# Opening of the kernel: gain packed with the first input pair, three halved weight units, warm-up matmuls on `mean_w`

A Trainium2 kernel in raw Bass, reviewed for correctness before it was run.

## The reference

~~~python
import jax, jax.numpy as jnp
from jax import lax
import numpy as np
D_MODEL = 2048
BATCH = 1
SEQ = 256
DEPTH = 2
N_MIXERS = 2
EPS = 1e-6
CHUNK = 128
GMLP_WIDTH = D_MODEL
GMLP_GROUP = 128
GMLP_GROUPS = GMLP_WIDTH // GMLP_GROUP
HEAD_DIM = 128
HEADS_PER_GROUP = D_MODEL // 256
DILATION_CONFIGS = ((128, 1), (512, 4), (2048, 16))
N_DIL = len(DILATION_CONFIGS)
ATTN_WIDTH = HEADS_PER_GROUP * HEAD_DIM
QKV_WIDTH = 3 * N_DIL * ATTN_WIDTH
ROT_DIM = HEAD_DIM // 4
ROPE_THETA = 500000.0
FFN_DIM = 5632
CONV_WIDTH = 3
kernel_name = "hybrid_gmlp_dilated_attn_convffn"
def rms_norm(x, g):
    xf = x.astype(jnp.float32)
    y = xf * lax.rsqrt(jnp.mean(xf * xf, axis=-1, keepdims=True) + EPS)
    return (y * g.astype(jnp.float32)).astype(x.dtype)
def layer_norm(x, g, b):
    xf = x.astype(jnp.float32)
    mu = jnp.mean(xf, axis=-1, keepdims=True)
    xc = xf - mu
    var = jnp.mean(xc * xc, axis=-1, keepdims=True)
    y = xc * lax.rsqrt(var + EPS) * g.astype(jnp.float32) + b.astype(jnp.float32)
    return y.astype(x.dtype)
def rotary_tables(seq):
    pos = jnp.arange(seq, dtype=jnp.float32)
    inv = jnp.float32(ROPE_THETA) ** (-jnp.arange(0, ROT_DIM, 2, dtype=jnp.float32) / ROT_DIM)
    ang = pos[:, None] * inv[None, :]
    return jnp.cos(ang), jnp.sin(ang)
def apply_partial_rope(t, cos, sin):
    half = ROT_DIM // 2
    c = cos[None, :, None, None, :].astype(t.dtype)
    s = sin[None, :, None, None, :].astype(t.dtype)
    t1 = t[..., :half]
    t2 = t[..., half:ROT_DIM]
    return jnp.concatenate([t1 * c - t2 * s, t1 * s + t2 * c, t[..., ROT_DIM:]], axis=-1)
def gmlp_chunk_mixer(h, w_in, ln_g, ln_b, w_s, b_s, w_out):
    B, S, _ = h.shape
    z = jax.nn.gelu(h @ w_in)
    u, v = jnp.split(z, 2, axis=-1)
    v = layer_norm(v, ln_g, ln_b)
    vc = v.reshape(B, S // CHUNK, CHUNK, GMLP_GROUPS, GMLP_GROUP)
    causal = jnp.tril(jnp.ones((CHUNK, CHUNK), dtype=bool))
    ws = jnp.where(causal[None], w_s, 0).astype(v.dtype)
    mixed = jnp.einsum('gts,bnsgc->bntgc', ws, vc) + b_s.T[None, None, :, :, None].astype(v.dtype)
    return (u * mixed.reshape(B, S, GMLP_WIDTH)) @ w_out
def dilated_group_attention(q, k, v, window, dilation):
    B, S, H, E = q.shape
    d = dilation
    wb = window // dilation
    L = S // d
    nb = -(-L // wb)
    Lp = nb * wb
    pad_end = ((0, 0), (0, Lp - L), (0, 0), (0, 0), (0, 0))
    pad_front = ((0, 0), (wb, 0), (0, 0), (0, 0), (0, 0))
    def strided(t):
        return jnp.pad(t.reshape(B, L, d, H, E), pad_end)
    def context(t):
        tp = jnp.pad(t, pad_front).reshape(B, nb + 1, wb, d, H, E)
        return jnp.concatenate([tp[:, :-1], tp[:, 1:]], axis=2)
    qb = strided(q).reshape(B, nb, wb, d, H, E)
    kc = context(strided(k))
    vc = context(strided(v))
    s = jnp.einsum('bnqrhe,bnkrhe->bnrhqk', qb, kc).astype(jnp.float32) * (HEAD_DIM ** -0.5)
    qi = jnp.arange(wb)[:, None]
    kj = jnp.arange(2 * wb)[None, :]
    dist = wb + qi - kj
    band = (dist >= 0) & (dist <= wb)
    key_sub = jnp.arange(nb)[:, None] * wb - wb + jnp.arange(2 * wb)[None, :]
    mask = band[None] & (key_sub >= 0)[:, None, :]
    s = jnp.where(mask[None, :, None, None], s, -jnp.inf)
    m = jnp.max(s, axis=-1, keepdims=True)
    p = jnp.exp(s - m)
    den = jnp.sum(p, axis=-1, keepdims=True)
    lse = (m + jnp.log(den))[..., 0]
    o = jnp.einsum('bnrhqk,bnkrhe->bnqrhe', p / den, vc.astype(jnp.float32))
    o = o.reshape(B, Lp, d, H, E)[:, :L].reshape(B, S, H, E)
    lse = jnp.transpose(lse, (0, 1, 4, 2, 3)).reshape(B, Lp, d, H)[:, :L].reshape(B, S, H)
    return o, lse
def dilated_attention_mixer(h, w_qkv, w_o, cos, sin):
    B, S, _ = h.shape
    qkv = (h @ w_qkv).reshape(B, S, 3, N_DIL, HEADS_PER_GROUP, HEAD_DIM)
    q = apply_partial_rope(qkv[:, :, 0], cos, sin)
    k = apply_partial_rope(qkv[:, :, 1], cos, sin)
    v = qkv[:, :, 2]
    outs, lses = [], []
    for g, (window, dilation) in enumerate(DILATION_CONFIGS):
        o_g, l_g = dilated_group_attention(q[:, :, g], k[:, :, g], v[:, :, g], window, dilation)
        outs.append(o_g)
        lses.append(l_g)
    wts = jax.nn.softmax(jnp.stack(lses), axis=0)
    o = jnp.einsum('gbsh,gbshe->bshe', wts, jnp.stack(outs))
    return o.reshape(B, S, ATTN_WIDTH).astype(h.dtype) @ w_o
def conv_ffn(h, w_gate, w_up, conv_w, conv_b, w_down):
    g = h @ w_gate
    g = lax.conv_general_dilated(
        g, conv_w[:, None, :].astype(g.dtype), window_strides=(1,),
        padding=[(CONV_WIDTH - 1, 0)], dimension_numbers=('NWC', 'WIO', 'NWC'),
        feature_group_count=FFN_DIM) + conv_b.astype(g.dtype)
    return (jax.nn.silu(g) * (h @ w_up)) @ w_down
def setup_inputs(seed: int = 0) -> dict:
    key = jax.random.key(seed)
    ks = jax.random.split(key, 24)
    n_a = (DEPTH + 1) // 2
    n_b = DEPTH // 2
    f32 = jnp.float32
    def dense(k, shape, fan_in):
        return jax.random.normal(k, shape, f32) * (fan_in ** -0.5)
    def gain(k, shape):
        return 1.0 + 0.02 * jax.random.normal(k, shape, f32)
    return {
        "x": jax.random.normal(ks[0], (BATCH, SEQ, D_MODEL), f32),
        "a_ln": gain(ks[1], (n_a, D_MODEL)),
        "a_w_in": dense(ks[2], (n_a, D_MODEL, 2 * GMLP_WIDTH), D_MODEL),
        "a_sgu_ln_g": gain(ks[3], (n_a, GMLP_WIDTH)),
        "a_sgu_ln_b": 0.02 * jax.random.normal(ks[4], (n_a, GMLP_WIDTH), f32),
        "a_w_s": dense(ks[5], (n_a, GMLP_GROUPS, CHUNK, CHUNK), CHUNK),
        "a_b_s": gain(ks[6], (n_a, GMLP_GROUPS, CHUNK)),
        "a_w_out": dense(ks[7], (n_a, GMLP_WIDTH, D_MODEL), GMLP_WIDTH),
        "b_ln": gain(ks[8], (n_b, D_MODEL)),
        "b_w_qkv": dense(ks[9], (n_b, D_MODEL, QKV_WIDTH), D_MODEL),
        "b_w_o": dense(ks[10], (n_b, ATTN_WIDTH, D_MODEL), ATTN_WIDTH),
        "ffn_ln": gain(ks[11], (DEPTH, D_MODEL)),
        "ffn_w_gate": dense(ks[12], (DEPTH, D_MODEL, FFN_DIM), D_MODEL),
        "ffn_w_up": dense(ks[13], (DEPTH, D_MODEL, FFN_DIM), D_MODEL),
        "ffn_conv_w": dense(ks[14], (DEPTH, CONV_WIDTH, FFN_DIM), CONV_WIDTH),
        "ffn_conv_b": 0.02 * jax.random.normal(ks[15], (DEPTH, FFN_DIM), f32),
        "ffn_w_down": dense(ks[16], (DEPTH, FFN_DIM, D_MODEL), FFN_DIM),
        "final_ln": gain(ks[17], (D_MODEL,)),
    }
def reference(x, a_ln, a_w_in, a_sgu_ln_g, a_sgu_ln_b, a_w_s, a_b_s, a_w_out,
              b_ln, b_w_qkv, b_w_o, ffn_ln, ffn_w_gate, ffn_w_up, ffn_conv_w,
              ffn_conv_b, ffn_w_down, final_ln):
    cos, sin = rotary_tables(x.shape[1])
    h = x
    for i in range(DEPTH):
        j = i // N_MIXERS
        if i % N_MIXERS == 0:
            h = h + gmlp_chunk_mixer(rms_norm(h, a_ln[j]), a_w_in[j], a_sgu_ln_g[j],
                                     a_sgu_ln_b[j], a_w_s[j], a_b_s[j], a_w_out[j])
        else:
            h = h + dilated_attention_mixer(rms_norm(h, b_ln[j]), b_w_qkv[j], b_w_o[j], cos, sin)
        h = h + conv_ffn(rms_norm(h, ffn_ln[i]), ffn_w_gate[i], ffn_w_up[i],
                         ffn_conv_w[i], ffn_conv_b[i], ffn_w_down[i])
    return rms_norm(h, final_ln)
_drawn_inputs = setup_inputs
def setup_inputs(seed=0):
    import zlib
    import numpy as np
    out = dict(_drawn_inputs(seed))
    spreads = {}
    factors = {'a_ln': 3.035,
     'a_sgu_ln_g': 7.091,
     'a_sgu_ln_b': 6.998,
     'a_b_s': 4.583,
     'b_ln': 8.0,
     'ffn_ln': 3.277,
     'ffn_conv_b': 4.669,
     'final_ln': 2.82}
    for name, (base, spread) in spreads.items():
        noise = np.random.default_rng([zlib.crc32(name.encode()), seed]).standard_normal(out[name].shape)
        drawn = base * np.exp(spread * noise) if base else spread * noise
        out[name] = __import__('jax').numpy.asarray(drawn.astype(out[name].dtype))
    for name, factor in factors.items():
        out[name] = (out[name] * factor).astype(out[name].dtype)
    return out
~~~

## The kernel before

This version passed the check below.

Parts that the change does not touch are left out, as marked.

~~~python
from contextlib import ExitStack
import numpy as np
import concourse.bass as bass
from concourse import mybir
F32 = mybir.dt.float32
F32R = mybir.dt.float32r
BF16 = mybir.dt.bfloat16
U16 = mybir.dt.uint16
ACT = mybir.ActivationFunctionType
ALU = mybir.AluOpType
AX_X = mybir.AxisListType.X
P = 128
S = 256
D = 2048
KT = D // P
FFN = 5632
FB = FFN // P
HEADS = 8
GROUPS = 3
E = 128
CHUNK = 128
EPS = 1e-6
ROT = E // 4
HALF = ROT // 2
THETA = 500000.0
DILATIONS = ((128, 1), (512, 4), (2048, 16))
MASKED = -1e30
UT = 8
RING = 4
AHEAD = 2
UC = UT * P
U_V = 0
U_U = U_V + KT * KT // UT
U_AO = U_U + KT * KT // UT
U_F0 = U_AO + KT * KT // UT
U_D0 = U_F0 + 2 * FB * KT // UT
U_QKV = U_D0 + KT * FB // UT
V_TILES = 4
V_BLOCKS = HEADS * GROUPS // V_TILES
V_UNITS = V_TILES * KT // UT
V_FIRST = V_BLOCKS - 2
QK_BLOCKS = 2 * GROUPS * HEADS // V_TILES
U_HEADS = U_QKV + V_FIRST * V_UNITS
HEAD_STEPS = (QK_BLOCKS + 2) * V_UNITS
U_VLAST = U_HEADS + QK_BLOCKS * V_UNITS
U_WO = U_HEADS + HEAD_STEPS
U_F1 = U_WO + KT * HEADS // UT
U_D1 = U_F1 + 2 * FB * KT // UT
UNITS = U_D1 + KT * FB // UT
P_AO = 0
P_F0 = P_AO + KT // 2
P_D0 = P_F0
P_QKV = P_D0 + KT // 2
P_WO = P_QKV
P_F1 = P_WO + KT // 2
P_D1 = P_F1
X_LOADS = KT // 2
BESIDE = 2
ABREAST = 3
HALVED = 2
SQUARED_EARLY = {4: 0, 5: 1, 8: 2, 10: 3}
SQUARED_AT = {10: (4, 5), 11: (6, 7)}
COLS = 4 * P
BLOCKS = D // COLS
BLOCK_UNITS = KT * 4 // UT
V_ORDER = [(c, n) for n in range(BESIDE) for c in range(ABREAST)] + \
    [(c, n) for c in range(ABREAST) for n in range(BESIDE, BLOCK_UNITS)] + \
    [(c, n) for c in range(ABREAST, BLOCKS) for n in range(BLOCK_UNITS)]
V_DONE = [1 + max(u for u, (b, _) in enumerate(V_ORDER) if b == c) for c in range(BLOCKS)]
X_UNITS = [V_ORDER.index((0, n)) for n in range(BLOCK_UNITS)]
OPENING = X_UNITS[-1] + 1
SKEW = 32
LINE = 256
LAST_UNITS = FB * 4 // UT
ENDING = RING
MIX_AT = {12: 0, 16: 1, 21: 2, 28: 3}
U_GATE_AT = (16, 19, 25, 32)
U_CUT_AT = (17, 21, 26, 32)
U_SET_AT = (21, 25, 30, 36)
AO_SPLIT = ((0, range(6)), (1, range(4)), (0, range(6, 8)), (1, range(4, 8)), (2, range(8)), (3, range(8)))
AO_ORDER = [(c, n) for c, ns in AO_SPLIT for n in ns]
AO_DONE = [1 + max(u for u, (b, _) in enumerate(AO_ORDER) if b == c) for c in range(BLOCKS)]
R_U = 0
R_AO = R_U + BLOCKS
R_D0 = R_AO + BLOCKS
R_QK = R_D0 + BLOCKS
ROW_TURNS = 4 * 16
SET_AFTER = 4
H_CUT_AT = (9, 4, 4, 4)
H_TURN_AT = (11, 6, 6, 6)
H_SET_AT = (20, 18, 18, 18)
F_UNITS = 4 * KT // UT
F_BLOCKS = 2 * FB // 4
F_ORDER = [(0, n) for n in range(6)] + [(1, 0), (1, 1), (0, 6), (0, 7)] + [(1, n) for n in range(2, F_UNITS)]
F_MEAN_AT = 9
F_CUTS = 2 * F_BLOCKS
F_TURNS = 4 * 16
LEAD = F_UNITS + AHEAD + RING
FIRST_TURNS_AT = {4: (0, 0), 5: (0, 1), 6: (1, 0), 7: (1, 1)}
TURNS_AT = {2: (0, 0), 3: (0, 1), 5: (1, 0), 6: (1, 1)}
BY_DMA = HEADS - 2
SCORED_AT = [24 * (n // 2) + (23, 35)[n % 2] for n in range(HEADS - 1)] + [103]
ATTEND_AT = [SCORED_AT[n] + 14 for n in range(BY_DMA - 1)] + [106]
QR_AT = [24 * (n // 2) + (15, 23)[n % 2] for n in range(HEADS)]
VS_AT = [SCORED_AT[n] + 6 for n in range(BY_DMA)] + [106]
P_TURNS = 4 * 16
LOW_LATER = 3
C_BLN = 0
C_FLN = KT
C_CONV = 3 * KT
VECS = C_CONV + 2 * 4 * FB
GAINS = {1: C_FLN, 2: C_BLN, 3: C_FLN + KT}
NORM_PAIRS = KT // 2
def pair_of(j):
    return bass.ds(2 * j, 2)
def one(c):
# ... lines 117 to 121 left out
SC = 2 * Q0
def by_parity(ap):
    return ap.rearrange("p (i r) -> p r i", r=2)
def pieces(ap):
    return ap.rearrange("p (r q i) -> p r q i", r=2, q=2)
def woven(ap):
    return ap.rearrange("p (a b) -> p b a", a=2)
def parities(ap):
    return ap.rearrange("p (r i) -> p r i", r=2)
def trunk(nc, w_stream, x_t, gain_d, vecs_d, ln_row, ws_t, bs_t, mask_d, rope_d, fin_row, out):
    with ExitStack() as ctx:
        def sb(name, shape, dt=F32):
            return ctx.enter_context(nc.sbuf_tensor(name, shape, dt))
        def sem(name):
            return ctx.enter_context(nc.semaphore(name))
        row = 2 * S * 4
        sb("lead", [P, (-(-(-nc.sbuf_base // 64) * 64) % row) // 4])
        raw = [sb(f"raw{i}", [P, UC]) for i in range(RING)]
        w_hi = [sb(f"w_hi{i}", [P, UC + LINE // 4], F32R) for i in range(RING)]
        w_lo = [sb(f"w_lo{i}", [P, UC + LINE // 4], F32R) for i in range(RING)]
        h = sb("h", [P, KT, S])
        x_at = nc.sbuf_base + SKEW
        arena_at = x_at + KT * row
        arena_bytes = FB * row + LINE
        sb("moving", [P, (KT + FB) * 2 * S + (SKEW + LINE) // 4])
        X = nc.alloc_sbuf_tensor_at("X", [P, KT, 2 * S], F32R, offset=x_at)
        assert x_at % row == SKEW and arena_at % row == SKEW
        vecs = sb("vecs", [P, VECS])
        gain = sb("gain", [P, KT])
        tok_std = sb("tok_std", [P, 2])
        tok_rinv = sb("tok_rinv", [P, 2])
        v_rows = sb("v_rows", [P, 2, BLOCKS])
        v_sum = sb("v_sum", [P, 2])
        v_shift = sb("v_shift", [P, 2])
        v_squares = sb("v_squares", [P, 2, 2])
        v_var = sb("v_var", [P, 2])
        v_std = sb("v_std", [P, 2])
        v_rinv = sb("v_rinv", [P, 2])
# ... lines 160 to 178 left out
        rope = sb("rope", [P, 2, 4, HALF])
        def place(name, at, shape, dt=F32):
            assert at + int(np.prod(shape[1:])) * 4 <= arena_bytes
            return nc.alloc_sbuf_tensor_at(name, shape, dt, offset=arena_at + at)
        hid = place("hid", 0, [P, FB, 2 * S], F32R)
        BLK = S * 4
        V = place("V", 0, [P, 2, D])
        U = place("U", KT * BLK, [P, 2, D])
        GX = place("GX", 2 * KT * BLK, [P, KT, 2 * S], F32R)
        at = 4 * KT * BLK
        WS = place("WS", at, [P, KT, P])
        row_feats = [place(f"row_feats{i}", at + (8 + 4 * i) * BLK, [P, 4, S]) for i in range(2)]
        v_junk = place("v_junk", 2 * KT * BLK, [P, D // 2])
        ln_gain = place("ln_gain", 3 * KT * BLK, [P, D])
        ln_bias = place("ln_bias", 3 * KT * BLK + D * 4, [P, D])
        warm_r = place("warm_r", 2 * KT * BLK, [P, 2 * S], F32R)
        warm_b = place("warm_b", 2 * KT * BLK + 2 * BLK, [P, 2 * S], BF16)
        OX = place("OX", 0, [P, HEADS, 2 * S], F32R)
        at = HEADS * 2 * BLK
        QK = [place(f"QK{i}", at + i * 6 * BLK, [P, GROUPS, 2, S]) for i in range(2)]
        at += 12 * BLK
        VA = place("VA", at, [P, 2, HEADS * GROUPS * E])
        at += 2 * HEADS * GROUPS * E * 4
        qk_rows = place("qk_rows", at, [P, 2, COLS])
        at += 4 * BLK
        sm = place("sm", at, [P, SC])
        pt = [place(f"pt{i}", at + (1 + i) * SC * 4, [P, 2, S]) for i in range(2)]
        p_hi = [place(f"p_hi{i}", at + (1 + i) * SC * 4 + 2 * BLK, [P, 2, S], F32R) for i in range(2)]
        mask = place("mask", at + 3 * SC * 4, [P, SC])
        at += 4 * SC * 4
        down_feats = [nc.alloc_sbuf_tensor_at(f"down_feats{i}", [P, 4, S], F32, offset=x_at + (12 + 2 * i) * row)
# ... lines 210 to 214 left out
        QR = [place(f"QR{i}", at + i * 4 * BLK, [P, 2, 2 * S], F32R) for i in range(2)]
# ... lines 216 to 218 left out
        VS = [place(f"VS{i}", at + i * 2 * BLK, [P, 2, 2, E], F32R) for i in range(2)]
        Z = nc.alloc_sbuf_tensor_at("Z", [P, 2, D], F32, offset=x_at)
        y_junk = nc.alloc_sbuf_tensor_at("y_junk", [P, 2, COLS], F32, offset=x_at + 2 * D * 4)
        planes = nc.alloc_sbuf_tensor_at("planes", [P, 2, 4, S], U16, offset=x_at + 2 * D * 4 + 2 * COLS * 4)
        fin_gain = nc.alloc_sbuf_tensor_at("fin_gain", [P, D], F32, offset=x_at + 3 * D * 4)
        acc = [ctx.enter_context(nc.psum_tensor(f"acc{i}", [P, 2, 2 * S], F32)) for i in range(2)]
        sc_ps = ctx.enter_context(nc.psum_tensor("sc_ps", [P, 3, 512], F32))
        sc_flat = sc_ps[:, :, :].rearrange("p b c -> p (b c)")
        misc = ctx.enter_context(nc.psum_tensor("misc", [P, 512], F32))
        v_acc = [acc[0], acc[1], sc_ps, acc[1]]
        mix_banks = [[sc_ps[:, 0, :], sc_ps[:, 1, :]], [sc_ps[:, 2, :], misc[:, :]]]
        out_ps = [sc_ps[:, 2, 0:S], misc[:, 0:S]]
        score_parts = ((0, Q0, 0), (Q0, SC, Q0))
        raw_landed = [sem(f"raw_landed{i}") for i in range(RING)]
        raw_half = [sem(f"raw_half{i}") for i in range(HALVED)]
        hi_half = sem("hi_half")
        lo_half = sem("lo_half")
        gain_landed = sem("gain_landed")
        vecs_landed = sem("vecs_landed")
        ln_landed = sem("ln_landed")
        x_landed = [sem(f"x_landed{i}") for i in range(X_LOADS)]
        ws_landed = sem("ws_landed")
        bs_landed = sem("bs_landed")
        mask_landed = sem("mask_landed")
        rope_landed = sem("rope_landed")
        out_written = sem("out_written")
        hi_ready = sem("hi_ready")
        lo_ready = sem("lo_ready")
        units_done = sem("units_done")
        warm_set = sem("warm_set")
        cleared = sem("cleared")
        ident_set = sem("ident_set")
        ws_masked = sem("ws_masked")
# ... lines 252 to 379 left out
        def turned_of(t, g):
            return p_turns[:, t, P * (2 * g - 1):2 * P * g]
        def token_runs(tile):
            return tile[:, :, :].rearrange("p t (n q) -> p t n q", n=2)
        def sm_plane(r):
# ... lines 385 to 391 left out
        def vec(c):
            return vecs[:, c:c + 1]
        def placed(tiles, slot, u, a=0, b=UC):
            turned = u < U_WO or u >= U_F1
            at = SKEW // 4 if turned else 0
# ... lines 397 to 399 left out
        def pair_tiles(u):
            i = X_UNITS.index(u)
            return 2 * i, 2 * i + 1
        def first_v(h_):
            return VA[:, :, E * GROUPS * h_:E * (GROUPS * h_ + 1)]
        block = ctx.enter_context(nc.Block())
        @block.sync
        def _(sp):
            def load(u, q, slot):
                sp.dma_start(raw[slot][:, :], w_stream[u, :, :]).then_inc(raw_landed[slot], 16)
            def load_x(i):
                sp.dma_start(h[:, 2 * i:2 * i + 2, :], x_t[:, 2 * i:2 * i + 2, :]).then_inc(x_landed[i], 16)
            for u in range(RING):
                if u in X_UNITS:
                    load_x(X_UNITS.index(u))
                if u < HALVED:
                    sp.dma_start(raw[u][:, 0:UC // 2], w_stream[u, :, 0:UC // 2]).then_inc(raw_half[u], 16)
                    sp.dma_start(raw[u][:, UC // 2:UC], w_stream[u, :, UC // 2:UC]).then_inc(raw_landed[u], 16)
                else:
                    load(u, 0, u)
            for u in range(RING, OPENING):
                if u in X_UNITS:
                    load_x(X_UNITS.index(u))
                sp.wait_ge(lo_ready, u + 1 - RING)
                load(u, u // RING, u % RING)
            sp.dma_start(vecs[:, :], vecs_d).then_inc(vecs_landed, 16)
            def next_unit(u):
                sp.wait_ge(lo_ready, u + 1 - RING)
                load(u, None, u % RING)
            def loads(first, last):
                with sp.Fori(first // RING, last // RING) as q:
                    for slot in range(RING):
                        sp.wait_ge(lo_ready, RING * q + (slot + 1 - RING))
                        load(RING * q + slot, q, slot)
            def turn_planes(layer, b, p, r):
                sp.wait_ge(f_cut, F_CUTS * layer + 2 * b + r + 1)
                if b > 0:
                    sp.wait_ge(gu_set, 4 * b + (4 * F_BLOCKS * layer + 2 * p - 2))
                for t in range(2):
                    a = 2 * P * p
                    sp.dma_start(f_turned[p][r][:, :, P * t:P * (t + 1)],
                                 turned_planes[r][:, t, a:a + 2 * P].rearrange("p (g f) -> p g f", g=2),
                                 transpose=True).then_inc(f_landed[layer][p], 16)
            def turn_head(h_, r):
                sp.wait_ge(p_cut, 2 * h_ + r + 1)
                wait_pos(sp, p_set, 2 * h_)
                for t in range(2):
                    sp.dma_start(p_landing[r][:, t, :].rearrange("p (n q) -> p n q", n=4),
                                 p_planes[:, r, 2 * S * t:2 * S * (t + 1)].rearrange("p (n q) -> p n q", n=4),
                                 transpose=True).then_inc(p_landed[h_ % 2], 16)
            def turn_rows(n, r):
                sp.wait_ge(row_cut, 2 * n + r + 1)
                wait_pos(sp, row_set, 2 * n)
                for t in range(2):
                    sp.dma_start(row_planes[r][:, :, P * t:P * (t + 1)],
                                 turned_planes[r][:, t, :].rearrange("p (g f) -> p g f", g=4),
                                 transpose=True).then_inc(row_landed, 16)
            def loads_and_turns(at, turns):
                for n, u in turns:
# ... lines 459 to 502 left out
            def store(t, half):
                cols = slice(D // 2 * half, D // 2 * (half + 1))
                sp.dma_start(out[P * t:P * (t + 1), cols], Z[:, t, cols]).then_inc(out_written, 16)
            for t in range(2):
                for half in range(2):
                    sp.wait_ge(y_out_dve[t], half + 1)
                    sp.wait_ge(y_out_act[t], half + 1)
                    store(t, half)
            sp.wait_ge(out_written, 4 * 16)
        @block.gpsimd
        def _(pool):
            nc.gpsimd.memset(mean_w[:, :], 1.0 / D).then_inc(cleared, 1)
            nc.gpsimd.memset(eps[:, :], EPS).then_inc(cleared, 1)
            nc.gpsimd.memset(gu[:, :, 0:2], 0.0).then_inc(cleared, 1)
            nc.gpsimd.memset(ident[:, :], 0.0).then_inc(cleared, 1)
            pool.wait_ge(cleared, 4)
            nc.gpsimd.affine_select(out=ident[:, :], in_=ident[:, :], compare_op=ALU.not_equal, fill=1.0,
                                    base=0, pattern=[[-1, P]], channel_multiplier=1).then_inc(ident_set, 1)
            def norm_sums(n, pairs):
                pool.wait_ge(ms_ready, n)
                if n == 2:
                    pool.wait_ge(f_cut, F_CUTS)
                if n == 3:
                    pool.wait_ge(attended, BY_DMA)
                nc.gpsimd.memset(ssum[:, :], 0.0).then_inc(ss_clear, 1)
                pool.wait_ge(ss_clear, n + 1)
                with pool.Fori(0, pairs) as i:
                    pool.wait_ge(squared, pairs * (n - 1) + 1 + i)
                    pool.wait_ge(ss_added, pairs * n + i)
                    nc.gpsimd.tensor_tensor(ssum[:, :], ssum[:, :], sq[:, :, :].rearrange("p a b -> p (a b)"),
                                            ALU.add).then_inc(ss_added, 1)
                pool.wait_ge(ss_added, pairs * (n + 1))
                nc.gpsimd.tensor_tensor(ssum[:, 0:S], ssum[:, 0:S], ssum[:, S:2 * S], ALU.add).then_inc(ss_folded, 1)
            nc.gpsimd.memset(ssum[:, :], 0.0).then_inc(ss_clear, 1)
            pool.wait_ge(ss_clear, 1)
            pool.wait_ge(units_done, U_V + OPENING + 1)
            pool.dma_start(WS[:, :, :], ws_t).then_inc(ws_landed, 16)
            pool.wait_ge(units_done, U_V + OPENING + 5)
            pool.dma_start(ws_bias[:, :], bs_t).then_inc(bs_landed, 16)
            pool.wait_ge(units_done, U_V + 2 * BLOCK_UNITS + 3)
            pool.dma_start(ln_gain[:, :], ln_row[0:1, :].partition_broadcast(P)).then_inc(ln_landed, 16)
            pool.wait_ge(units_done, U_V + 3 * BLOCK_UNITS)
            pool.dma_start(ln_bias[:, :], ln_row[1:2, :].partition_broadcast(P)).then_inc(ln_landed, 16)
            pool.wait_ge(ws_landed, 16)
            nc.gpsimd.affine_select(out=WS[:, :, :], in_=WS[:, :, :], compare_op=ALU.is_ge, fill=0.0,
                                    base=0, pattern=[[0, KT], [1, P]], channel_multiplier=-1).then_inc(ws_masked, 1)
            norm_sums(1, KT // 2)
            norm_sums(2, KT // 2)
            pool.wait_ge(units_done, U_QKV)
            pool.dma_start(rope[:, :, :], rope_d).then_inc(rope_landed, 16)
            pool.dma_start(mask[:, :], mask_d).then_inc(mask_landed, 16)
            pool.wait_ge(p_set, 2 * BY_DMA)
            nc.gpsimd.memset(gu[:, :, 0:2], 0.0).then_inc(cleared, 1)
            norm_sums(3, KT // 2)
            pool.wait_ge(units_done, U_D1)
            pool.dma_start(fin_gain[:, :], fin_row.partition_broadcast(P)).then_inc(fin_landed, 16)
        @block.scalar
        def _(act):
            def split_step(first, s, rounds=0):
# ... lines 562 to 564 left out
                wait_pos(act, units_done, RING * rounds + (c + 1 - RING))
                nc.scalar.activation(placed(w_hi, slot, exact(c, rounds)), raw[slot][:, :], ACT.Copy).then_inc(hi_ready, 1)
            def settled():
                act.wait_ge(vecs_landed, 16)
            def square_pair(n, pr):
                wait_pos(act, ss_added, NORM_PAIRS * n + pr)
                nc.scalar.activation(sq[:, :, :], h[:, pair_of(pr), :], ACT.Square).then_inc(squared, 1)
            def norm_high(n, pr):
                settled()
# ... lines 574 to 612 left out
            def h_turn(c, n):
# ... lines 614 to 618 left out
                act.dma_start(turned_planes[r][:, t, P * k:P * (k + 1)], planes[:, r, k, P * t:P * (t + 1)],
                              transpose=True).then_inc(h_turned[c], 16)
            def y_square(c, t):
                n = 2 * c + t
# ... lines 623 to 663 left out
                    first = isinstance(i, int) and b == 0
                    if first and k == 1:
                        token_root(1 + 2 * layer)
                    if k == (2 if first else 0):
                        f_evac(layer, u0, b, i)
                    if not isinstance(i, int) or b > 0:
                        f_stage(layer, 4 * i + (2 * b - 2 + k // 4), k % 4)
            def token_root(n):
                act.wait_ge(ms_ready, n + 1)
                act.wait_ge(cleared, 4)
                nc.scalar.activation(tok_std[:, :], misc[:, S:S + 2], ACT.Sqrt, bias=eps[:, :]).then_inc(tok_rms, 1)
            def ffn(layer, u0, ud, pd):
                for s in range(4, F_UNITS):
                    split_step(u0, s)
                    if layer == 0:
                        block_norm(1, P_AO, BLOCKS - 1, s)
                for b in range(2):
                    f_block(layer, u0, b)
                with act.Fori(1, F_BLOCKS // 2) as i:
# ... lines 683 to 700 left out
                    c = s // LAST_UNITS
                    k = s % LAST_UNITS - H_TURN_AT[c]
                    if 0 <= k < 8:
                        h_turn(c, 2 * k)
                        h_turn(c, 2 * k + 1)
                nc.scalar.activation(std[:, 0:1], eps[:, :], ACT.Sqrt).then_inc(rms_ready, 1)
                for t in range(2):
                    y_square(BLOCKS - 1, t)
                    y_out(t)
            act.dma_start(gain[:, :], gain_d).then_inc(gain_landed, 16)
            act.wait_ge(cleared, 4)
            nc.scalar.activation(std[:, 0:1], eps[:, :], ACT.Copy).then_inc(rms_ready, 1)
            act.wait_ge(gain_landed, 16)
            def x_high(kt):
                act.wait_ge(x_landed[kt // 2], 16)
                nc.scalar.activation(X[:, kt, 0:S], h[:, kt, :], ACT.Copy, scale=gain[:, kt:kt + 1]).then_inc(x_hi, 1)
            def x_square(i):
                wait_pos(act, ss_added, i - 1)
                nc.scalar.activation((tsum, hc)[i % 2][:, :, :], h[:, pair_of(i), :], ACT.Square).then_inc(x_squared, 1)
            x_high(0)
            for u in range(HALVED):
                act.wait_ge(raw_half[u], 16)
                nc.scalar.activation(placed(w_hi, u, u, 0, UC // 2), raw[u][:, 0:UC // 2], ACT.Copy).then_inc(hi_half, 1)
                if u == 0:
                    x_high(1)
                act.wait_ge(raw_landed[u], 16)
                nc.scalar.activation(placed(w_hi, u, u, UC // 2, UC), raw[u][:, UC // 2:UC], ACT.Copy).then_inc(hi_ready, 1)
            for u in range(HALVED, OPENING):
                if u in X_UNITS:
                    for kt in pair_tiles(u):
                        x_high(kt)
                split_step(U_V, u - AHEAD)
                if u in SQUARED_EARLY:
                    x_square(SQUARED_EARLY[u])
            for s in range(OPENING - AHEAD, BLOCKS * BLOCK_UNITS + 4):
                split_step(U_V, s)
                for i in SQUARED_AT.get(s, ()):
                    x_square(i)
                if s == BLOCK_UNITS + 5:
                    act.wait_ge(ms_ready, 1)
                    act.wait_ge(cleared, 4)
                    nc.scalar.activation(tok_std[:, :], misc[:, S:S + 2], ACT.Sqrt, bias=eps[:, :]).then_inc(tok_rms, 1)
                if s == BLOCK_UNITS + 6:
                    v_evac(0, 0)
                    v_evac(0, 1)
                for c in range(1, BLOCKS):
                    if s in (V_DONE[c], V_DONE[c] + 1):
                        v_evac(c, s - V_DONE[c])
                if s == BLOCKS * BLOCK_UNITS + 3:
                    v_square(0)
            for k in range(4, KT * KT // UT + 4):
                split_step(U_U, k)
                if k < 7:
                    v_square(k - 3)
                if k == 8:
                    act.wait_ge(v_var_ready, 1)
                    act.wait_ge(cleared, 4)
                    nc.scalar.activation(v_std[:, :], v_var[:, :], ACT.Sqrt, bias=eps[:, :], scale=1.0 / D)\
                        .then_inc(v_std_ready, 1)
                if k % BLOCK_UNITS == 0:
                    u_evac(k // BLOCK_UNITS - 1)
                for c in range(BLOCKS - 1):
                    if k == U_SET_AT[c] + 1:
                        gx_high(c)
            for s in range(4, BLOCKS * BLOCK_UNITS + 4):
                split_step(U_AO, s)
# ... lines 767 to 861 left out
        def _(dve):
# ... lines 863 to 869 left out
            def x_low(n, pr):
                for b in range(2):
# ... lines 872 to 875 left out
                    nc.vector.scalar_tensor_tensor(to, source, vecs[:, one(GAINS[n] + 2 * pr + b)], high,
                                                   ALU.mult, ALU.subtract).then_inc(x_ready, 1)
            def add_to_h(blocks_, source, done, summed, halves):
                dve.wait_ge(units_done, done)
                to = tsum[:, 0:source.shape[1], :]
                nc.vector.tensor_tensor(to, h[:, blocks_, :], source[:, :, 0:S], ALU.add).then_inc(half_added, 1)
                dve.wait_ge(half_added, halves + 1)
                nc.vector.tensor_tensor(h[:, blocks_, :], to, source[:, :, S:2 * S], ALU.add).then_inc(pair_summed, 1)
            def residual(n, pair, pr, s, done):
# ... lines 885 to 946 left out
                        token_inverse(1 + 2 * layer)
                    at = k - (3 if first else 1)
                    if at in (0, 1):
                        f_cut_plane(layer, b, i, at)
            def token_inverse(n):
                dve.wait_ge(tok_rms, n + 1)
                nc.vector.reciprocal(tok_rinv[:, :], tok_std[:, :]).then_inc(tok_rinv_ready, 1)
            def ffn(layer, u0, ud, pd):
                if layer:
                    dve.wait_ge(cleared, 5)
                for s in range(4, F_UNITS):
                    split_step(u0, s)
                    if layer == 0:
                        product_rows(1, R_AO + BLOCKS - 1, P_AO, BLOCKS - 1, U_F0, s)
                for b in range(2):
                    f_block(layer, u0, b)
                with dve.Fori(1, F_BLOCKS // 2) as i:
                    for b in range(2):
                        f_block(layer, u0, b, i)
# ... lines 966 to 1022 left out
                        dve.wait_ge(y_squared, 2 * (BLOCKS - 1))
                        nc.vector.reduce_sum(y_part[:, :], y_rows[:, :, 0:BLOCKS - 1], AX_X).then_inc(y_parted, 1)
                        dve.wait_ge(y_parted, 1)
                        nc.vector.tensor_scalar(y_bias[:, :], y_part[:, :], 1.0 / D, EPS, ALU.mult, ALU.add)\
                            .then_inc(y_biased, 1)
                for t in range(2):
                    y_add(BLOCKS - 1, t)
                    y_out(t)
            nc.vector.memset(conv[:, :], 0.0).then_inc(hid_ready, 1)
            nc.vector.memset(warm_r[:, :].bitcast(F32), 0.0).then_inc(warm_set, 1)
            nc.vector.memset(warm_b[:, :], 0.0).then_inc(warm_set, 1)
            dve.wait_ge(gain_landed, 16)
            def first_low(kt):
                dve.wait_ge(x_hi, kt + 1)
                nc.vector.scalar_tensor_tensor(X[:, kt, S:2 * S], h[:, kt, :], gain[:, kt:kt + 1], X[:, kt, 0:S],
                                               ALU.mult, ALU.subtract).then_inc(x_ready, 1)
            def add_square(i):
                dve.wait_ge(x_squared, i + 1)
                dve.wait_ge(ss_clear, 1)
                wait_pos(dve, ss_added, i)
                source = (tsum, hc)[i % 2]
                nc.vector.tensor_tensor(ssum[:, :], ssum[:, :], source[:, :, :].rearrange("p a b -> p (a b)"),
                                        ALU.add).then_inc(ss_added, 1)
            first_low(0)
            for u in range(HALVED):
                dve.wait_ge(hi_half, u + 1)
                nc.vector.tensor_tensor(placed(w_lo, u, u, 0, UC // 2), raw[u][:, 0:UC // 2], placed(w_hi, u, u, 0, UC // 2),
# ... lines 1050 to 1053 left out
                nc.vector.tensor_tensor(placed(w_lo, u, u, UC // 2, UC), raw[u][:, UC // 2:UC],
                                        placed(w_hi, u, u, UC // 2, UC), ALU.subtract).then_inc(lo_ready, 1)
            for u in range(HALVED, OPENING):
                if u in X_UNITS:
# ... lines 1058 to 1184 left out
            def max_scores(h_):
                for t, (a, b, _) in enumerate(score_parts):
                    dve.wait_ge(masked, 2 * h_ + t + 1)
                    nc.vector.reduce_max(nmax[:, t:t + 1], sm[:, a:b], AX_X, negate=True).then_inc(maxed, 1)
            def normalize(h_):
                dve.wait_ge(exped, 2 * h_ + 2)
# ... lines 1191 to 1269 left out
        def _(pe):
# ... lines 1271 to 1285 left out
            def token_unit(u, slot, banks, moving, k0, k_tiles, needs=None, kind=None):
                kind = u if kind is None else kind
                pe.wait_ge(lo_ready, u + 1)
                for j in range(2):
# ... lines 1290 to 1294 left out
                    for t in range(2):
                        bank = banks[:, t, :]
                        xh, xl = moving[:, kt, P * t:P * (t + 1)], moving[:, kt, S + P * t:S + P * (t + 1)]
                        nc.tensor.matmul(bank, xh, hi, start=(kt == 0), stop=False)
                        nc.tensor.matmul(bank, xl, hi, start=False, stop=False)
                        op = nc.tensor.matmul(bank, xh, lo, start=False, stop=(kt == k_tiles - 1))
                op.then_inc(units_done, 1)
            def first_unit(u):
                for j in range(2):
                    hi = woven(placed(w_hi, u, u, COLS * j, COLS * (j + 1)))
                    lo = woven(placed(w_lo, u, u, COLS * j, COLS * (j + 1)))
                    halves = [(acc[u][:, t, :], X[:, j, P * t:P * (t + 1)], X[:, j, S + P * t:S + P * (t + 1)])
                              for t in range(2)]
                    pe.wait_ge((hi_half, hi_ready)[j], u + 1)
                    pe.wait_ge(x_hi, j + 1)
                    for bank, xh, xl in halves:
                        nc.tensor.matmul(bank, xh, hi, start=(j == 0), stop=False)
                    pe.wait_ge(x_ready, j + 1)
                    for bank, xh, xl in halves:
                        nc.tensor.matmul(bank, xl, hi, start=False, stop=False)
                    pe.wait_ge((lo_half, lo_ready)[j], u + 1)
                    for bank, xh, xl in halves:
                        op = nc.tensor.matmul(bank, xh, lo, start=False, stop=False)
                op.then_inc(units_done, 1)
            def two_pairs(u, pair, moving, k_tiles, needs=None, after=None):
# ... lines 1320 to 1386 left out
            def first_down():
                hid_made_to(0, FB - 5)
                for c in range(BLOCKS):
                    if c < 2:
                        pe.wait_ge(f_evacuated, 2 * (F_BLOCKS - 1 + c))
                    else:
                        pe.wait_ge(row_cut, 2 * (R_D0 + c - 1))
                    for n in range(LAST_UNITS):
                        def needs(kt, c=c):
                            if c == 0 and kt >= FB - 4:
                                hid_made_to(0, kt)
                        u = U_D0 + LAST_UNITS * c + n
                        token_unit(u, u % RING, acc[c % 2], hid, 2 * n, FB, needs)
            pe.wait_ge(warm_set, 2)
            for n, (tile, cols) in enumerate(((warm_r, 512),) * 8):
                nc.tensor.matmul(acc[1][:, 1, 0:cols], tile[:, 0:P], tile[:, 0:cols], start=True, stop=True)
            pe.wait_ge(cleared, 4)
            pe.wait_ge(ident_set, 1)
            for u, (c, n) in enumerate(V_ORDER):
                if c == ABREAST and n == 0:
                    pe.wait_ge(v_gelued, 4)
                if u < HALVED:
                    first_unit(u)
                else:
                    token_unit(U_V + u, u % RING, v_acc[c], X, 2 * n, KT, normed_ready(0) if c == 0 else None)
                if u == BLOCK_UNITS + 4:
                    token_mean_square(0, lambda t: ssum[:, P * t:P * (t + 1)])
# ... lines 1414 to 1558 left out
def stream(a_w_in, a_w_out, b_w_qkv, b_w_o, gate, up, down):
# ... lines 1560 to 1574 left out
    return np.concatenate([weave(units[:U_WO]), units[U_WO:U_F1], weave(units[U_F1:])])
def columns(v):
    return v.reshape(-1, P).T
def rope_table():
# ... lines 1579 to 1582 left out
def mask_table():
    out = []
    for qt in range(2):
        for window, dilation in DILATIONS:
            for keys in [np.arange(r, S, 2) for r in range(2) if dilation % 2 or r == qt]:
                dist = np.arange(qt, S, 2)[:, None] - keys[None, :]
                seen = (dist >= 0) & (dist <= window) & (dist % dilation == 0)
                out.append(np.where(seen, np.float32(0), np.float32(MASKED)))
    return np.concatenate([out[4 * qt + n] for qt in range(2) for n in (0, 2, 1, 3)], 1).astype(np.float32)
def kernel(x, a_ln, a_w_in, a_sgu_ln_g, a_sgu_ln_b, a_w_s, a_b_s, a_w_out, b_ln, b_w_qkv, b_w_o,
           ffn_ln, ffn_w_gate, ffn_w_up, ffn_conv_w, ffn_conv_b, ffn_w_down, final_ln):
    import concourse.bacc as bacc
    from concourse.bass_utils import run_bass_kernel_spmd
    f = np.asarray
    conv = [columns(v) for layer in range(2) for v in (*f(ffn_conv_w)[layer], f(ffn_conv_b)[layer])]
    arrays = {
        "w_stream": stream(f(a_w_in)[0], f(a_w_out)[0], f(b_w_qkv)[0], f(b_w_o)[0],
                           f(ffn_w_gate), f(ffn_w_up), f(ffn_w_down)),
        "x_t": f(x)[0].T.reshape(KT, P, S).transpose(1, 0, 2),
        "gain_d": columns(f(a_ln)[0]),
        "vecs_d": np.concatenate([columns(f(v)) for v in (b_ln[0], ffn_ln[0], ffn_ln[1])] + conv, 1),
        "ln_row": np.stack([f(a_sgu_ln_g)[0], f(a_sgu_ln_b)[0]]),
        "ws_t": f(a_w_s)[0].transpose(2, 0, 1),
        "bs_t": f(a_b_s)[0].T,
        "mask_d": mask_table(),
        "rope_d": rope_table(),
        "fin_row": f(final_ln).reshape(1, -1),
    }
    nc = bacc.Bacc("TRN2", target_bir_lowering=False, num_devices=1)
    arrays = {name: np.ascontiguousarray(a) for name, a in arrays.items()}
    args = [nc.dram_tensor(name, a.shape, F32, kind="ExternalInput").ap() for name, a in arrays.items()]
    out = nc.dram_tensor("out", (S, D), F32, kind="ExternalOutput").ap()
# ... lines 1615 to 1618 left out
~~~

## The change

The change shortens the time to the first real matmul. The first norm's gain is stored in front of `x_t` and arrives in one DMA with the first pair of x tiles, through a tile that spans the adjacent `gain` and `h`. This frees the Activation queue to fetch the first half of weight unit 0, and a third weight unit is now loaded and split in halves. The warm-up matmuls use `mean_w`, which GpSimd sets first, so the two zeroing memsets on the Vector engine go away.

~~~diff
--- before.py
+++ after.py
@@ -56,9 +56,9 @@
 P_D1 = P_F1
 X_LOADS = KT // 2
 BESIDE = 2
 ABREAST = 3
-HALVED = 2
+HALVED = 3
 SQUARED_EARLY = {4: 0, 5: 1, 8: 2, 10: 3}
 SQUARED_AT = {10: (4, 5), 11: (6, 7)}
 COLS = 4 * P
 BLOCKS = D // COLS
@@ -127,28 +127,30 @@
 def woven(ap):
     return ap.rearrange("p (a b) -> p b a", a=2)
 def parities(ap):
     return ap.rearrange("p (r i) -> p r i", r=2)
-def trunk(nc, w_stream, x_t, gain_d, vecs_d, ln_row, ws_t, bs_t, mask_d, rope_d, fin_row, out):
+def trunk(nc, w_stream, x_t, vecs_d, ln_row, ws_t, bs_t, mask_d, rope_d, fin_row, out):
     with ExitStack() as ctx:
         def sb(name, shape, dt=F32):
             return ctx.enter_context(nc.sbuf_tensor(name, shape, dt))
         def sem(name):
             return ctx.enter_context(nc.semaphore(name))
         row = 2 * S * 4
-        sb("lead", [P, (-(-(-nc.sbuf_base // 64) * 64) % row) // 4])
+        sb("lead", [P, ((-(-(-nc.sbuf_base // 64) * 64) - KT * 4) % row) // 4])
+        gain_at = nc.sbuf_base
+        gain = sb("gain", [P, KT])
+        h = sb("h", [P, KT, S])
+        gain_and_pair = nc.alloc_sbuf_tensor_at("gain_and_pair", [P, KT + 2 * S], F32, offset=gain_at)
         raw = [sb(f"raw{i}", [P, UC]) for i in range(RING)]
         w_hi = [sb(f"w_hi{i}", [P, UC + LINE // 4], F32R) for i in range(RING)]
         w_lo = [sb(f"w_lo{i}", [P, UC + LINE // 4], F32R) for i in range(RING)]
-        h = sb("h", [P, KT, S])
         x_at = nc.sbuf_base + SKEW
         arena_at = x_at + KT * row
         arena_bytes = FB * row + LINE
         sb("moving", [P, (KT + FB) * 2 * S + (SKEW + LINE) // 4])
         X = nc.alloc_sbuf_tensor_at("X", [P, KT, 2 * S], F32R, offset=x_at)
         assert x_at % row == SKEW and arena_at % row == SKEW
         vecs = sb("vecs", [P, VECS])
-        gain = sb("gain", [P, KT])
         tok_std = sb("tok_std", [P, 2])
         tok_rinv = sb("tok_rinv", [P, 2])
         v_rows = sb("v_rows", [P, 2, BLOCKS])
         v_sum = sb("v_sum", [P, 2])
@@ -190,10 +192,8 @@
         row_feats = [place(f"row_feats{i}", at + (8 + 4 * i) * BLK, [P, 4, S]) for i in range(2)]
         v_junk = place("v_junk", 2 * KT * BLK, [P, D // 2])
         ln_gain = place("ln_gain", 3 * KT * BLK, [P, D])
         ln_bias = place("ln_bias", 3 * KT * BLK + D * 4, [P, D])
-        warm_r = place("warm_r", 2 * KT * BLK, [P, 2 * S], F32R)
-        warm_b = place("warm_b", 2 * KT * BLK + 2 * BLK, [P, 2 * S], BF16)
         OX = place("OX", 0, [P, HEADS, 2 * S], F32R)
         at = HEADS * 2 * BLK
         QK = [place(f"QK{i}", at + i * 6 * BLK, [P, GROUPS, 2, S]) for i in range(2)]
         at += 12 * BLK
@@ -232,9 +232,8 @@
         raw_landed = [sem(f"raw_landed{i}") for i in range(RING)]
         raw_half = [sem(f"raw_half{i}") for i in range(HALVED)]
         hi_half = sem("hi_half")
         lo_half = sem("lo_half")
-        gain_landed = sem("gain_landed")
         vecs_landed = sem("vecs_landed")
         ln_landed = sem("ln_landed")
         x_landed = [sem(f"x_landed{i}") for i in range(X_LOADS)]
         ws_landed = sem("ws_landed")
@@ -407,14 +406,17 @@
         def _(sp):
             def load(u, q, slot):
                 sp.dma_start(raw[slot][:, :], w_stream[u, :, :]).then_inc(raw_landed[slot], 16)
             def load_x(i):
-                sp.dma_start(h[:, 2 * i:2 * i + 2, :], x_t[:, 2 * i:2 * i + 2, :]).then_inc(x_landed[i], 16)
+                at = KT + 2 * S * i
+                sp.dma_start(h[:, pair_of(i), :].rearrange("p k s -> p (k s)"), x_t[:, at:at + 2 * S]).then_inc(x_landed[i], 16)
+            sp.dma_start(gain_and_pair[:, :], x_t[:, 0:KT + 2 * S]).then_inc(x_landed[0], 16)
             for u in range(RING):
-                if u in X_UNITS:
+                if u in X_UNITS[1:]:
                     load_x(X_UNITS.index(u))
                 if u < HALVED:
-                    sp.dma_start(raw[u][:, 0:UC // 2], w_stream[u, :, 0:UC // 2]).then_inc(raw_half[u], 16)
+                    if u > 0:
+                        sp.dma_start(raw[u][:, 0:UC // 2], w_stream[u, :, 0:UC // 2]).then_inc(raw_half[u], 16)
                     sp.dma_start(raw[u][:, UC // 2:UC], w_stream[u, :, UC // 2:UC]).then_inc(raw_landed[u], 16)
                 else:
                     load(u, 0, u)
             for u in range(RING, OPENING):
@@ -510,13 +512,13 @@
                     store(t, half)
             sp.wait_ge(out_written, 4 * 16)
         @block.gpsimd
         def _(pool):
-            nc.gpsimd.memset(mean_w[:, :], 1.0 / D).then_inc(cleared, 1)
+            nc.gpsimd.memset(mean_w[:, :], 1.0 / D).then_inc(warm_set, 1)
             nc.gpsimd.memset(eps[:, :], EPS).then_inc(cleared, 1)
             nc.gpsimd.memset(gu[:, :, 0:2], 0.0).then_inc(cleared, 1)
             nc.gpsimd.memset(ident[:, :], 0.0).then_inc(cleared, 1)
-            pool.wait_ge(cleared, 4)
+            pool.wait_ge(cleared, 3)
             nc.gpsimd.affine_select(out=ident[:, :], in_=ident[:, :], compare_op=ALU.not_equal, fill=1.0,
                                     base=0, pattern=[[-1, P]], channel_multiplier=1).then_inc(ident_set, 1)
             def norm_sums(n, pairs):
                 pool.wait_ge(ms_ready, n)
@@ -669,9 +671,9 @@
                     if not isinstance(i, int) or b > 0:
                         f_stage(layer, 4 * i + (2 * b - 2 + k // 4), k % 4)
             def token_root(n):
                 act.wait_ge(ms_ready, n + 1)
-                act.wait_ge(cleared, 4)
+                act.wait_ge(cleared, 3)
                 nc.scalar.activation(tok_std[:, :], misc[:, S:S + 2], ACT.Sqrt, bias=eps[:, :]).then_inc(tok_rms, 1)
             def ffn(layer, u0, ud, pd):
                 for s in range(4, F_UNITS):
                     split_step(u0, s)
@@ -706,12 +708,11 @@
                 nc.scalar.activation(std[:, 0:1], eps[:, :], ACT.Sqrt).then_inc(rms_ready, 1)
                 for t in range(2):
                     y_square(BLOCKS - 1, t)
                     y_out(t)
-            act.dma_start(gain[:, :], gain_d).then_inc(gain_landed, 16)
-            act.wait_ge(cleared, 4)
+            act.dma_start(raw[0][:, 0:UC // 2], w_stream[0, :, 0:UC // 2]).then_inc(raw_half[0], 16)
+            act.wait_ge(cleared, 3)
             nc.scalar.activation(std[:, 0:1], eps[:, :], ACT.Copy).then_inc(rms_ready, 1)
-            act.wait_ge(gain_landed, 16)
             def x_high(kt):
                 act.wait_ge(x_landed[kt // 2], 16)
                 nc.scalar.activation(X[:, kt, 0:S], h[:, kt, :], ACT.Copy, scale=gain[:, kt:kt + 1]).then_inc(x_hi, 1)
             def x_square(i):
@@ -737,9 +738,9 @@
                 for i in SQUARED_AT.get(s, ()):
                     x_square(i)
                 if s == BLOCK_UNITS + 5:
                     act.wait_ge(ms_ready, 1)
-                    act.wait_ge(cleared, 4)
+                    act.wait_ge(cleared, 3)
                     nc.scalar.activation(tok_std[:, :], misc[:, S:S + 2], ACT.Sqrt, bias=eps[:, :]).then_inc(tok_rms, 1)
                 if s == BLOCK_UNITS + 6:
                     v_evac(0, 0)
                     v_evac(0, 1)
@@ -753,9 +754,9 @@
                 if k < 7:
                     v_square(k - 3)
                 if k == 8:
                     act.wait_ge(v_var_ready, 1)
-                    act.wait_ge(cleared, 4)
+                    act.wait_ge(cleared, 3)
                     nc.scalar.activation(v_std[:, :], v_var[:, :], ACT.Sqrt, bias=eps[:, :], scale=1.0 / D)\
                         .then_inc(v_std_ready, 1)
                 if k % BLOCK_UNITS == 0:
                     u_evac(k // BLOCK_UNITS - 1)
@@ -952,9 +953,9 @@
                 dve.wait_ge(tok_rms, n + 1)
                 nc.vector.reciprocal(tok_rinv[:, :], tok_std[:, :]).then_inc(tok_rinv_ready, 1)
             def ffn(layer, u0, ud, pd):
                 if layer:
-                    dve.wait_ge(cleared, 5)
+                    dve.wait_ge(cleared, 4)
                 for s in range(4, F_UNITS):
                     split_step(u0, s)
                     if layer == 0:
                         product_rows(1, R_AO + BLOCKS - 1, P_AO, BLOCKS - 1, U_F0, s)
@@ -1028,11 +1029,8 @@
                 for t in range(2):
                     y_add(BLOCKS - 1, t)
                     y_out(t)
             nc.vector.memset(conv[:, :], 0.0).then_inc(hid_ready, 1)
-            nc.vector.memset(warm_r[:, :].bitcast(F32), 0.0).then_inc(warm_set, 1)
-            nc.vector.memset(warm_b[:, :], 0.0).then_inc(warm_set, 1)
-            dve.wait_ge(gain_landed, 16)
             def first_low(kt):
                 dve.wait_ge(x_hi, kt + 1)
                 nc.vector.scalar_tensor_tensor(X[:, kt, S:2 * S], h[:, kt, :], gain[:, kt:kt + 1], X[:, kt, 0:S],
                                                ALU.mult, ALU.subtract).then_inc(x_ready, 1)
@@ -1302,9 +1300,9 @@
             def first_unit(u):
                 for j in range(2):
                     hi = woven(placed(w_hi, u, u, COLS * j, COLS * (j + 1)))
                     lo = woven(placed(w_lo, u, u, COLS * j, COLS * (j + 1)))
-                    halves = [(acc[u][:, t, :], X[:, j, P * t:P * (t + 1)], X[:, j, S + P * t:S + P * (t + 1)])
+                    halves = [(v_acc[u][:, t, :], X[:, j, P * t:P * (t + 1)], X[:, j, S + P * t:S + P * (t + 1)])
                               for t in range(2)]
                     pe.wait_ge((hi_half, hi_ready)[j], u + 1)
                     pe.wait_ge(x_hi, j + 1)
                     for bank, xh, xl in halves:
@@ -1396,12 +1394,12 @@
                             if c == 0 and kt >= FB - 4:
                                 hid_made_to(0, kt)
                         u = U_D0 + LAST_UNITS * c + n
                         token_unit(u, u % RING, acc[c % 2], hid, 2 * n, FB, needs)
-            pe.wait_ge(warm_set, 2)
-            for n, (tile, cols) in enumerate(((warm_r, 512),) * 8):
-                nc.tensor.matmul(acc[1][:, 1, 0:cols], tile[:, 0:P], tile[:, 0:cols], start=True, stop=True)
-            pe.wait_ge(cleared, 4)
+            pe.wait_ge(warm_set, 1)
+            for n in range(9):
+                nc.tensor.matmul(acc[1][:, 1, 0:P], mean_w[:, :], mean_w[:, :], start=True, stop=True)
+            pe.wait_ge(cleared, 3)
             pe.wait_ge(ident_set, 1)
             for u, (c, n) in enumerate(V_ORDER):
                 if c == ABREAST and n == 0:
                     pe.wait_ge(v_gelued, 4)
@@ -1597,10 +1595,9 @@
     conv = [columns(v) for layer in range(2) for v in (*f(ffn_conv_w)[layer], f(ffn_conv_b)[layer])]
     arrays = {
         "w_stream": stream(f(a_w_in)[0], f(a_w_out)[0], f(b_w_qkv)[0], f(b_w_o)[0],
                            f(ffn_w_gate), f(ffn_w_up), f(ffn_w_down)),
-        "x_t": f(x)[0].T.reshape(KT, P, S).transpose(1, 0, 2),
-        "gain_d": columns(f(a_ln)[0]),
+        "x_t": np.concatenate([columns(f(a_ln)[0]), f(x)[0].T.reshape(KT, P, S).transpose(1, 0, 2).reshape(P, KT * S)], 1),
         "vecs_d": np.concatenate([columns(f(v)) for v in (b_ln[0], ffn_ln[0], ffn_ln[1])] + conv, 1),
         "ln_row": np.stack([f(a_sgu_ln_g)[0], f(a_sgu_ln_b)[0]]),
         "ws_t": f(a_w_s)[0].transpose(2, 0, 1),
         "bs_t": f(a_b_s)[0].T,
~~~

## The check

The check is the build for the chip, then a run in the instruction-level simulator with its race detector on. The run must end, and the outputs must be finite and agree with the reference within bounds. The ways it can end:

A. it passes
B. a data race: two accesses to the same memory (SBUF, PSUM or DRAM) that nothing orders, a PSUM bank conflict among them
C. a semaphore race: a wait that different increments can meet, or an increment or clear that is not ordered with a wait and can change what the wait sees
D. deadlock or hang: instructions wait on each other for ever, whether the build finds the cycle, the simulator stops, or the run times out
E. NaN or inf turns up in an output or on the way
F. wrong values: finite, but they differ from the reference by more than the check allows
G. a read of memory that was never written or still holds another tile's data, or an access out of bounds
H. the build refuses the kernel: no space, an operand or instruction that the hardware rules do not allow, or a check of the builder such as low-precision accumulation
I. the chip stops the program with an error

## The review, before the run

**Placement of `gain`, `h` and `gain_and_pair`.** This deserves the closest arithmetic. `lead` now ends 64 bytes short of a multiple of `row` = 2048. `gain` takes KT·4 = 64 bytes, so `h` starts on the multiple, directly behind it.
- `gain_and_pair` has 16 + 512 columns from `gain_at`, which is exactly `gain` plus `h[:, 0:2, :]`.
- From `h` to `x_at` lie 16384 + 16384 + 2·17408 = 67584 = 33·2048 bytes, plus `SKEW`. The assert on `x_at % row` therefore holds.
- This needs the allocator to step by 64 bytes or a divisor of it, which the old `lead` formula already supposed.
- SBUF use does not grow unless the old `lead` was empty. Later tensors move by 64 bytes, which keeps 32-byte alignment for the transposes.

**Layout of `x_t`.** The host array has 16 + 16·256 = 4112 columns, with the gain first. `load_x(7)` reads 3600 to 4112, the exact end. `h[:, pair_of(i), :]` is contiguous, so its rearrange is plain. Pair 0 is skipped by `X_UNITS[1:]`, so each `x_landed[i]` gets one increment of 16.

**Order of the gain.** `x_high` waits `x_landed[kt // 2]`, and its first call waits on `x_landed[0]`, which now covers `gain`. The Vector engine lost its `gain_landed` wait, but `first_low` waits `x_hi`, which ScalarE raises after that wait. Its read of `h` was already ordered this way.

**HALVED = 3.** `X_UNITS` is 0, 3, 6 to 11, so unit 2 is (c=2, n=0) and needs only x tiles 0 and 1.
- `first_unit` reads tiles j = 0, 1 and now writes `v_acc[u]`. For u = 2 that is `sc_ps` banks 0 and 1, the banks that `token_unit` used and continues with. `acc[u]` would have run past its two entries.
- `start=(j == 0)` opens each bank once.
- `hi_half` and `lo_half` reach 3, matching `u + 1`. `hi_ready` and `lo_ready` still rise once per unit.
- The ordinary loops start at `HALVED`, so unit 2 is not split twice.
- `raw_landed[2]` gets 16 from the second half. The refill at unit 6 waits `lo_ready` ≥ 3, after both halves were read.

**Unit 0 from two queues.** ScalarE issues the first half on `raw_half[0]`, and SP skips it with `if u > 0`. The halves are disjoint. The refill of `raw[0]` at unit 4 follows `raw_half[0]`, `hi_half`, the Vector engine and `lo_ready` in turn. None of the first SP loads waits, so no cycle can form.

**Warm-up.** `mean_w` now raises `warm_set` once and PE waits for 1. PE's later uses follow in its own program order. The nine results go to `acc[1][:, 1, 0:P]`, which unit 1 reopens with `start=True` over the whole bank. The values are finite. The shape must be [P, P] in fp32; its declaration is not shown, and the memset without a bitcast agrees with fp32.

**Count of `cleared`.** It now receives `eps`, `gu` and `ident`, so 3, and the late `gu` memset makes 4. Every shown wait moved from 4 to 3, and the layer-1 wait from 5 to 4. A leftover 4 in unshown code would stall for ever if it stands ahead of work that the late `gu` memset waits for, and a leftover 5 anywhere. The set of edited places looks complete.

**Removed tiles.** `warm_r` and `warm_b` lay under `GX` and `v_junk`, and no shown code depends on their zeros. One semaphore is added and one dropped. Numerics are unchanged.

The least trusted place is the pair of facts outside the shown lines: the shape of `mean_w` and any further wait on `cleared`.

A 0.88, B 0.02, C 0.01, D 0.03, E 0.005, F 0.01, G 0.01, H 0.03, I 0.005

Forecast: A

## The result

The version read memory that it had not written, or went out of bounds.

~~~text
RuntimeError: Attempt to read data for sbuf tensor h (id: 8) accessed memory that's potentially conflicting with
  - gain_and_pair_49 (line 142, 
~~~

## The repair

A later version passed the same check. Against the failing version:

~~~diff
--- before.py
+++ after.py
@@ -130,22 +130,21 @@
     return ap.rearrange("p (r i) -> p r i", r=2)
 def trunk(nc, w_stream, x_t, vecs_d, ln_row, ws_t, bs_t, mask_d, rope_d, fin_row, out):
     with ExitStack() as ctx:
         def sb(name, shape, dt=F32):
             return ctx.enter_context(nc.sbuf_tensor(name, shape, dt))
         def sem(name):
             return ctx.enter_context(nc.semaphore(name))
         row = 2 * S * 4
         sb("lead", [P, ((-(-(-nc.sbuf_base // 64) * 64) - KT * 4) % row) // 4])
-        gain_at = nc.sbuf_base
-        gain = sb("gain", [P, KT])
-        h = sb("h", [P, KT, S])
-        gain_and_pair = nc.alloc_sbuf_tensor_at("gain_and_pair", [P, KT + 2 * S], F32, offset=gain_at)
+        gain_h = sb("gain_h", [P, KT + KT * S])
+        gain = gain_h[:, 0:KT]
+        h = gain_h[:, KT:KT + KT * S].rearrange("p (k s) -> p k s", k=KT)
         raw = [sb(f"raw{i}", [P, UC]) for i in range(RING)]
         w_hi = [sb(f"w_hi{i}", [P, UC + LINE // 4], F32R) for i in range(RING)]
         w_lo = [sb(f"w_lo{i}", [P, UC + LINE // 4], F32R) for i in range(RING)]
         x_at = nc.sbuf_base + SKEW
         arena_at = x_at + KT * row
         arena_bytes = FB * row + LINE
         sb("moving", [P, (KT + FB) * 2 * S + (SKEW + LINE) // 4])
         X = nc.alloc_sbuf_tensor_at("X", [P, KT, 2 * S], F32R, offset=x_at)
         assert x_at % row == SKEW and arena_at % row == SKEW
@@ -402,20 +401,20 @@
         def first_v(h_):
             return VA[:, :, E * GROUPS * h_:E * (GROUPS * h_ + 1)]
         block = ctx.enter_context(nc.Block())
         @block.sync
         def _(sp):
             def load(u, q, slot):
                 sp.dma_start(raw[slot][:, :], w_stream[u, :, :]).then_inc(raw_landed[slot], 16)
             def load_x(i):
                 at = KT + 2 * S * i
-                sp.dma_start(h[:, pair_of(i), :].rearrange("p k s -> p (k s)"), x_t[:, at:at + 2 * S]).then_inc(x_landed[i], 16)
-            sp.dma_start(gain_and_pair[:, :], x_t[:, 0:KT + 2 * S]).then_inc(x_landed[0], 16)
+                sp.dma_start(gain_h[:, at:at + 2 * S], x_t[:, at:at + 2 * S]).then_inc(x_landed[i], 16)
+            sp.dma_start(gain_h[:, 0:KT + 2 * S], x_t[:, 0:KT + 2 * S]).then_inc(x_landed[0], 16)
             for u in range(RING):
                 if u in X_UNITS[1:]:
                     load_x(X_UNITS.index(u))
                 if u < HALVED:
                     if u > 0:
                         sp.dma_start(raw[u][:, 0:UC // 2], w_stream[u, :, 0:UC // 2]).then_inc(raw_half[u], 16)
                     sp.dma_start(raw[u][:, UC // 2:UC], w_stream[u, :, UC // 2:UC]).then_inc(raw_landed[u], 16)
                 else:
                     load(u, 0, u)
~~~

## Why

The fault is an alias whose writes are read back under other names. The changed code allocates `gain` and `h` as two tensors. It then lays a third one over them: `gain_and_pair = nc.alloc_sbuf_tensor_at("gain_and_pair", [P, KT + 2 * S], F32, offset=gain_at)`. By the diff's line numbers this is line 142, the line that the message gives.

The sequence of events is short.
- SP issues `sp.dma_start(gain_and_pair[:, :], x_t[:, 0:KT + 2 * S]).then_inc(x_landed[0], 16)`. This one DMA writes the 64 bytes of `gain` and the first two k-tiles of `h`, all as `gain_and_pair`.
- Before their first read, no shown line writes those bytes as `h` or `gain`. `load_x` runs only for `X_UNITS[1:]`, so pair 0 is skipped.
- `x_high(0)` waits for `x_landed[0]` and then reads `h[:, kt, :]` and `gain[:, kt:kt + 1]`.

The simulator finds that the bytes read as `h` are held under `gain_and_pair`, and refuses: "Attempt to read data for sbuf tensor h (id: 8) accessed memory that's potentially conflicting with" that tensor. In code order the earliest read of `h` is in `x_high(0)`. The message does not name the instruction.

Overlap alone is not what it objects to. In the version that passed, `hid`, `V` and `OX` share arena addresses, and `X` and `Z` share others. There `X` is written under its own name before it is read; the writes of the others are in lines left out. Here the writer's name and the reader's name differ.

The address arithmetic is not at fault. `KT * 4` is 64 bytes, and the assert on `x_at % row == SKEW` stands before the blocks and did not fire. `h` therefore began directly behind `gain`. The order is not at fault either, since `x_landed[0]` stands between the DMA and the read.

The repair allocates one tensor, `gain_h = sb("gain_h", [P, KT + KT * S])`. It makes `gain` and `h` slices of it, and the first DMA becomes `sp.dma_start(gain_h[:, 0:KT + 2 * S], x_t[:, 0:KT + 2 * S])`. Writer and readers now name the same tensor, so the objection has no ground left. Addresses, bytes moved and semaphores stay the same. The repair therefore corrects what the checker can see of the data flow, and changes nothing in the data flow itself.

The new form of `load_x`, with `gain_h[:, at:at + 2 * S]`, names the same bytes as `h[:, pair_of(i), :]`, because `at` is `KT + 2 * S * i`. It lets one index serve both sides of the copy and, by this account, should not be needed against this message; the repair without it was not run. Nothing else in the change plays a part: `HALVED = 3`, `v_acc[u]`, the count of `cleared`, the `mean_w` warm-up and the unit 0 DMA from ScalarE are absent from the repair diff, and the repaired version passed.

Two things stay open. The message breaks off inside its first entry. Whether `gain`, also written only through the alias, would have been refused next was not run.

## On a chip

Most likely only the checker objects: the Trainium skill's page on SBUF describes an operand as a start address with steps and counts, with no tensor name in it, and the code puts the right bytes at those addresses and waits for `x_landed[0]` before the read. No chip run of this version is shown.

## The review in hindsight

The review reached the faulty line and cleared it. It wrote: "`gain_and_pair` has 16 + 512 columns from `gain_at`, which is exactly `gain` plus `h[:, 0:2, :]`." The arithmetic is right. The step that went wrong is the inference that matching addresses and an ordered wait make the read acceptable.

The same assumption carries "its first call waits on `x_landed[0]`, which now covers `gain`." That closes the race and leaves open whose bytes they are. The simulator also refuses, as with this ScalarE read of `h` in SBUF, a read of bytes that belong to another tensor, and that was never tested here, so G got 0.01.

The code shows it without a run. Listing for `gain` and for pair 0 of `h` every write under that very name ahead of the first read gives none: the gain DMA is deleted and `X_UNITS[1:]` skips pair 0. The only shown write before that read goes through a tensor from `alloc_sbuf_tensor_at`, and no shown line reads that tensor. The old overlay of `warm_r` on `GX`, by contrast, was set by a memset under its own name before the matmuls read it. This one is of a different kind.

The place named as least trusted, the shape of `mean_w` and further waits on `cleared`, had no part in the failure. The checks of `HALVED`, `v_acc[u]`, the queues and the counts hold, since the repaired version passed with those lines untouched.

## What to carry to other kernels

When a change lays a second tensor over existing ones, list for each name who writes it and who reads it. Where a name is read before anything has been written under it, and the bytes came through an overlaid tensor, this simulator refused the read here although addresses and semaphores were right. To fill two neighbouring buffers with one DMA, allocate one tensor and take both buffers as slices of it. The overlay of `warm_r` on `GX`, written under its own name before it was read, passed in the earlier version.
